# A change to a kernel

A Trainium2 kernel in raw Bass. Each change is traced through the code before it is run; then its result is given, and at the end why.

## The inputs

From the reference program:

~~~python
D_MODEL = 1024
BATCH = 1
SEQ = 512
DEPTH = 2
DEC_BATCH = 8
DEC_SEQ = 1
PAST_LEN = 512
PAGE_SIZE = 128
N_EVEN = (DEPTH + 1) // 2
N_ODD = DEPTH // 2
RMS_EPS = 1e-6
NEG = -1e30
HEAD_DIM = 64
A_HEADS = 8
A_WIDTH = A_HEADS * HEAD_DIM
A_BRANCHES = ((128, 1), (512, 4), (2048, 16))
A_MAX_WINDOW = 2048
A_KEYS = 128
A_BLOCK = 128
POOL_WINDOWS = (2, 4, 8, 16)
POOL_GROUPS = 4
POOL_WIDTH = D_MODEL - A_WIDTH
POOL_GROUP_DIM = POOL_WIDTH // POOL_GROUPS
POOL_HIST = max(POOL_WINDOWS) - 1
EVEN_IN = 3 * A_WIDTH + POOL_WIDTH
EVEN_MIX = A_WIDTH + POOL_WIDTH
GDN_HEADS = 8
GDN_DK = 128
GDN_DV = 128
GDN_QK = GDN_HEADS * GDN_DK
GDN_VW = GDN_HEADS * GDN_DV
GDN_CONV_CH = 2 * GDN_QK + GDN_VW
CONV_WIDTH = 4
GDN_CHUNK = 64
ODD_IN = GDN_CONV_CH + GDN_VW + 2 * GDN_HEADS
FFN_HIDDEN = -(-8 * D_MODEL // (3 * 256)) * 256
kernel_name = 'hybrid_dilated_pool_gdn_decoder_step'
F32 = jnp.float32
~~~

The reference program's inputs, by name, type and shape:

~~~text
x_prompt: float32 [1, 512, 1024]
x_sample: float32 [8, 1, 1024]
state_a_k: float32 [1, 8, 512, 8, 64]
state_a_v: float32 [1, 8, 512, 8, 64]
state_pool: float32 [1, 8, 15, 512]
state_conv: float32 [1, 8, 3, 3072]
state_gdn: float32 [1, 8, 8, 128, 128]
norm_mix: float32 [2, 1024]
norm_ffn: float32 [2, 1024]
w_in_a: float32 [1, 1024, 2048]
w_out_a: float32 [1, 1024, 1024]
w_pool: float32 [1, 4, 128, 128]
pool_scale: float32 [1, 512]
w_in_c: float32 [1, 1024, 4112]
w_conv_c: float32 [1, 4, 3072]
a_log_c: float32 [1, 8]
dt_bias_c: float32 [1, 8]
norm_out_c: float32 [1, 128]
w_out_c: float32 [1, 1024, 1024]
w_ffn_gate: float32 [2, 1024, 2816]
w_ffn_up: float32 [2, 1024, 2816]
w_ffn_down: float32 [2, 2816, 1024]
norm_final: float32 [1024]
~~~

## The kernel

This version passes the check below. Parts that the changes do not touch are left out, as marked.

~~~python
import math
from contextlib import ExitStack
import concourse.bass as bass
import numpy as np
from concourse import mybir
F32 = mybir.dt.float32
F32R = mybir.dt.float32r
ALU = mybir.AluOpType
ACT = mybir.ActivationFunctionType
AX = mybir.AxisListType
P = 128
D_MODEL = 1024
SEQ = 512
NS = 8
T = SEQ + NS
TH = T // 2
KD = D_MODEL // P
HEADS = 8
HD = 64
A_W = HEADS * HD
PAST = 512
POOL_HIST = 15
POOL_WINDOWS = (2, 4, 8, 16)
QB = SEQ // P
FFN = 2816
FT = FFN // P
PARTS = (8, 8, 6)
GH = 8
CONV = 4
# ... lines 30 to 37 left out
N_IN_A = 0
N_OUT_A = N_IN_A + 16
N_FFN0 = N_OUT_A + KD
N_FFN = 2 * FT + KD * len(PARTS)
N_IN_C = N_FFN0 + N_FFN
# ... lines 43 to 45 left out
BLOCK = KD * P
IN_A_TILES = [4 * r + t for r in (3, 2, 1, 0) for t in range(4)]
C_ID = 0
# ... lines 49 to 88 left out
def decode_table():
    dist = [PAST - t for t in range(PAST - KEYS_A, PAST)] + [PAST - 4 * r for r in range(KEYS_B)] + [0]
    rows = [[8.0 * (log_count(d) - slope(h) * d) for d in dist] for _ in range(NS) for h in range(HEADS)]
    return np.asarray(rows, np.float32)
def pool_table():
    rows = [[1.0 / min(t + 1, w) for t in range(SEQ)] + [1.0 / w] * NS for w in POOL_WINDOWS]
    return np.broadcast_to(np.asarray(rows, np.float32).reshape(1, -1), (P, len(rows) * T)).copy()
def select_table():
    return np.repeat(np.eye(NS, dtype=np.float32), P, 1)
# ... lines 98 to 107 left out
    def done(self, name, instruction):
        assert self.names[name] == self.n % len(self.names), (name, self.n)
        self.n += 1
        instruction.then_inc(self.sem, 1)
def build(nc, a, o):
    ctx = ExitStack()
    with ctx:
        def sem(name):
            return ctx.enter_context(nc.semaphore(name))
        def sb(name, cols, dt=F32, stack=ctx):
            shape = [P, *cols] if isinstance(cols, (list, tuple)) else [P, cols]
            return stack.enter_context(nc.sbuf_tensor(name, shape, dt))
# ... lines 120 to 123 left out
        wconv = sb("wconv", [CONV, 3 * GH])
# ... lines 125 to 128 left out
        w_hi = sb("w_hi", [2, BLOCK], F32R)
        w_lo = sb("w_lo", [2, BLOCK], F32R)
# ... lines 131 to 137 left out
        h_hi = sb("h_hi", [KD, T], F32R)
        h_lo = sb("h_lo", [KD, T], F32R)
# ... lines 140 to 143 left out
        with ExitStack() as s:
# ... lines 145 to 151 left out
            prod = sb("prod", [2, A_W], F32, s)
# ... lines 153 to 176 left out
        with ExitStack() as s:
            zc = sb("zc", [3, CONV - 1 + T], F32, s)
            y = sb("y", [3, T], F32, s)
            delta = sb("delta", G_END, F32, s)
            chist = sb("chist", [3 * GH, NS, CONV - 1], F32, s)
            cprod = sb("cprod", [3 * GH, NS], F32, s)
            rows = sb("rows", T, F32, s)
            acol = sb("acol", 4, F32, s)
            tokcols = sb("tokcols", [QB, 64], F32, s)
            z_rows = sb("z_rows", [3, P], F32, s)
            with ExitStack() as s1:
                wab_hi = sb("wab_hi", [KD, 64], F32R, s1)
                wab_lo = sb("wab_lo", [KD, 64], F32R, s1)
                crow = sb("crow", 3 * GH * P, F32, s1)
                ctmp = sb("ctmp", [3 * GH, NS], F32, s1)
                wab_raw = sb("wab_raw", [KD, 2 * GH], F32, s1)
                wab_pad = sb("wab_pad", [KD, 64], F32, s1)
                ab = sb("ab", T, F32, s1)
# ... lines 195 to 235 left out
        acc = ctx.enter_context(nc.psum_tensor("acc", [P, 4, 512], F32))
        aux = ctx.enter_context(nc.psum_tensor("aux", [P, 4, 512], F32))
# ... lines 238 to 254 left out
        ident = const[:, C_ID:C_ID + P]
# ... lines 256 to 263 left out
        w_hi_made, w_lo_made = sem("w_hi_made"), sem("w_lo_made")
        acc_full = sem("acc_full")
        acc_read = sem("acc_read")
        h_hi_made, h_lo_made, sq_made, ss_added = (sem(n) for n in ("h_hi_made", "h_lo_made", "sq_made", "ss_added"))
        ss_clear, ss_full, ln_made, rstd_made = (sem(n) for n in ("ss_clear", "ss_full", "ln_made", "rstd_made"))
        silu_made, gu_made, g_hi_made, g_lo_made = (sem(n) for n in ("silu_made", "gu_made", "g_hi_made", "g_lo_made"))
# ... lines 270 to 272 left out
        delta_in, crow_in, wab_in, acol_in, s_read, s_stored, st_stored, zr_stored = (
# ... lines 274 to 333 left out
        for g in range(4):
            pool_att += [f"run{g}{n}{x}" for n in range(g + 1) for x in "ab"] + [f"mean{g}", f"pool{g}"]
# ... lines 336 to 346 stand in the diff
            "pe": ["tail_q", "tail_k"],
            "act": ["tap_q", "tap_k", "silu_q", "silu_k", "silu_g"],
            "dve": ["z_q"] + taps("q") + ["z_k"] + taps("k"),
        }.items()}
        ga = {e: Steps(sem(f"heads_a_{e}"), n) for e, n in {
            "pe": ["gc", "beta", "ss_q", "tail_v", "ss_k", "kk", "t_turned", "p1", "t1", "p2", "u1", "t2", "p3", "u2", "t3",
# ... lines 353 to 360 left out
        gb = {e: Steps(sem(f"heads_b_{e}"), n) for e, n in {
# ... lines 362 to 375 left out
        def _(sp):
            def load(n, slot, src, kt=KD):
                if not isinstance(n, int) or n >= 2:
                    sp.wait_ge(w_lo_made, n - 1)
                sp.dma_start(w_raw[:, slot, 0:kt * P].rearrange("p (k m) -> p k m", m=P), src).then_inc(w_loaded[slot], 16)
            for b in range(QB):
                sp.dma_start(x_tok[:, b], a["x_prompt"][0, b * P:(b + 1) * P, :]).then_inc(x_in[b], 16)
# ... lines 383 to 388 left out
            sp.wait_ge(acc_full, N_OUT_A)
            sp.dma_start(o["pool_sample"][0, :, 0:POOL_HIST - 1, :], a["state_pool"][0, :, 1:POOL_HIST, :]).then_inc(copied, 16)
            sp.dma_start(o["conv_sample"][0, :, 0:CONV - 2, :], a["state_conv"][0, :, 1:CONV - 1, :]).then_inc(copied, 16)
            def cached(dst, src, b0, signal):
                cache = src[0, b0:b0 + 4].rearrange("b t h d -> t b (h d)")
                sp.dma_start(dst[:, :, 0, :], cache[PAST - KEYS_A:PAST]).then_inc(signal, 16)
                sp.dma_start(dst[0:KEYS_B, :, 1, :], cache[0:PAST - KEYS_A:4]).then_inc(signal, 16)
            def own_row(dst, r, b0, signal):
                for b in range(4):
                    sp.dma_start(dst[KEYS_B:KEYS_B + 1, b, 1, :], z_tok[b0 + b:b0 + b + 1, r, :]).then_inc(signal, 16)
            sp.wait_ge(at["dve"].sem, at["dve"].at("z_kept"))
# ... lines 400 to 403 left out
            sp.wait_ge(at["dve"].sem, at["dve"].at("sum_b3"))
            cached(ck, a["state_a_k"], 4, ck2_in)
            own_row(ck, 1, 4, self2_in)
            sp.wait_ge(at["dve"].sem, at["dve"].at(f"sum_b{NS - 1}"))
# ... lines 408 to 433 left out
            def turn(it, ahead=None, a_on=True, b_on=True):
# ... lines 435 to 452 left out
                if b_on:
                    sp.wait_ge(b_dve.sem, b_dve.at(f"s{QB - 1}", it - 2))
                    sp.dma_start(gdn_prompt, state[:]).then_inc(st_stored, 16)
                if ahead:
                    load(N_IN_C + 4 * it + 5, 1, ahead[1])
                if b_on:
                    sp.wait_ge(b_dve.sem, b_dve.at("s_new", it - 2))
                    sp.dma_start(gdn_sample, s_in[:]).then_inc(s_stored, 16)
# ... lines 461 to 474 left out
            for b in range(QB + 1):
                sp.wait_ge(fin["dve"].sem, fin["dve"].at(f"y_tok{b}"))
                if b < QB:
                    sp.dma_start(o["y_prompt"][0, b * P:(b + 1) * P, :], y_tok[:, b]).then_inc(y_stored, 16)
                else:
                    sp.dma_start(o["y_sample"].rearrange("b t d -> (b t) d"), y_tok[0:NS, b]).then_inc(y_stored, 16)
            sp.wait_ge(y_stored, 16 * (QB + 1))
            sp.wait_ge(stored, 16 * 5)
            for q in range(2):
                sp.wait_ge(k_stored[q], 32)
            sp.wait_ge(copied, 16 * (2 * NS + 2))
            sp.wait_ge(s_stored, 16 * GH)
            sp.wait_ge(st_stored, 16 * GH)
            sp.wait_ge(zr_stored, 32 * GH)
        @block.tensor
        def _(pe):
            def product(n, slot, kt, xh, xl, hi_at=None, lo_at=None):
                if not isinstance(n, int) or n >= 2:
                    pe.wait_ge(acc_read, n - 1)
                pe.wait_ge(w_hi_made, n + 1)
                for part, (w, x, ready) in enumerate(((w_hi, xh, hi_at), (w_hi, xl, lo_at), (w_lo, xh, None))):
                    if part == 2:
                        pe.wait_ge(w_lo_made, n + 1)
                    for k in range(kt):
                        if ready:
                            pe.wait_ge(*ready(k))
                        for b in range(2):
                            last = nc.tensor.matmul(acc[:, 2 * slot + b, 0:TH], w[:, slot, k * P:(k + 1) * P],
                                                    x[:, k, b * TH:(b + 1) * TH], start=part == 0 and k == 0,
                                                    stop=part == 2 and k == kt - 1)
                last.then_inc(acc_full, 1)
            def norm_sum(k):
                pe.wait_ge(ss_added, KD * (k + 1))
                for b in range(2):
                    mm = nc.tensor.matmul(aux[:, b, 0:TH], ones, ssum[:, b * TH:(b + 1) * TH], start=True, stop=True)
                mm.then_inc(ss_full, 1)
# ... lines 511 to 520 stand in the diff
                        product(base + 2 * i, 0, kt, g_hi, g_lo, lambda j: (g_hi_made, g_base + j + 1), lambda j: (g_lo_made, g_base + j + 1))
                        product(base + 2 * i + 1, 1, kt, g_hi, g_lo)
                    base += KD
                    g_base += kt
# ... lines 525 to 530 left out
            for m in range(KD):
                tr = nc.tensor.transpose(aux[:, 2, m * NS:(m + 1) * NS], xs_tok[0:NS, m * P:(m + 1) * P], ident[0:NS, 0:NS])
            U.done("xs", tr)
            for m in range(KD):
                if m >= 2:
                    pe.wait_ge(up["dve"].sem, up["dve"].at(f"x{m - 2}"))
                for b in range(QB):
                    if m == 0:
                        pe.wait_ge(x_in[b], 16)
# ... lines 540 to 546 stand in the diff
                pe.wait_ge(dve_at.sem, dve_at.at(("u_kept", "histT", "v_kept0", "v_kept1")[t]))
                for b in range(QB):
                    tr = nc.tensor.transpose(aux[:, 2 + t % 2, b * P:(b + 1) * P], zT[:, 8 + t, b * P:(b + 1) * P], ident)
                A.done(f"v_turned{t}", tr)
            def turn_k(t):
                pe.wait_ge(acc_read, 9 + t)
# ... lines 553 to 556 left out
                for b in range(QB):
                    tr = nc.tensor.transpose(aux[:, 2 + t % 2, b * P:(b + 1) * P], zT[:, 4 + t, b * P:(b + 1) * P], ident)
                A.done(f"k_turned{t}", tr)
            def pool_product(g):
                pe.wait_ge(at["pool"].sem, at["pool"].at(f"pool{g}"))
                pe.wait_ge(dve_at.sem, dve_at.at(f"tail_p{g}"))
                if g == 0:
                    pe.wait_ge(pool_in, 32)
                    pe.wait_ge(rstd_made, 1)
                else:
                    pe.wait_ge(dve_at.sem, dve_at.at(f"pool_lo{g - 1}"))
                for b in range(2):
                    mm = nc.tensor.matmul(auxv(0)[:, b], wpool[:, g], pooled[:, g % 2, b * TH:(b + 1) * TH], start=True, stop=True)
# ... lines 570 to 575 stand in the diff
                    for t in range(4):
                        tr = nc.tensor.transpose(aux[0:POOL_HIST + NS, 2, t * P:(t + 1) * P], zT[:, 12 + t, SEQ - POOL_HIST:T], ident)
                    A.done("u_turned", tr)
                    pe.wait_ge(hist_in, 16)
                    for g in range(4):
                        tr = nc.tensor.transpose(aux[:, 3, g * 120:(g + 1) * 120], hist_rows[0:120, g * P:(g + 1) * P], ident[0:120, 0:120])
# ... lines 582 to 588 left out
            pe.wait_ge(acc_read, 16)
            for r in range(3):
                for t in range(4):
                    tr = nc.tensor.transpose(acc[0:NS, r, t * P:(t + 1) * P], zT[:, 4 * r + t, SEQ:T], ident)
# ... lines 593 to 603 left out
            def turn_probs(h, b):
# ... lines 605 to 613 left out
                for k in range(b + 1):
                    tr = nc.tensor.transpose(aux[:, 2, k * P:(k + 1) * P], prob[:, h % 2, off + k * P:off + (k + 1) * P], ident)
# ... lines 616 to 658 left out
            for h in range(HEADS + 1):
# ... lines 660 to 667 left out
                if h:
                    weigh(h - 1, QB - 1)
                    if h % 2 == 0:
                        t = h // 2 - 1
                        pe.wait_ge(dve_at.sem, dve_at.at(f"o{h - 1}"))
                        for b in range(QB):
                            tr = nc.tensor.transpose(aux[:, 2, b * P:(b + 1) * P], o_tok[:, b], ident)
                        A.done(f"o_turned{t}", tr)
            pe.wait_ge(act_at.sem, act_at.all())
            pe.wait_ge(dve_at.sem, dve_at.all())
            for n in range(KD):
# ... lines 679 to 692 stand in the diff
                pe.wait_ge(h_lo_made, KD * 3)
                for k in range(KD):
                    for b in range(2):
# ... lines 696 to 720 stand in the diff
                ha, hb = it - 1, it - 2
                def wait(steps, name, h):
                    pe.wait_ge(steps.sem, steps.at(name, h))
                def weights_product(j):
                    if g_on and (a_on or j >= 12):
                        if j == 6 and a_on:
                            wait(ga["dve"], "z_v", ha)
                        if j in (12, 18):
                            wait(gg["dve"], "z_q" if j == 12 else "z_k", it)
                        product_sixth(N_IN_C + 4 * it + j // 6, j // 6 % 2, j % 6)
                def tail_rows(stage, h, name, n, zslot, slot):
                    pe.wait_ge(acc_read, n + 1)
# ... lines 733 to 741 left out
                def turned(name, bank, src):
                    for c in range(QB):
                        tr = nc.tensor.transpose(aux[:, bank, c * P:(c + 1) * P], src(c), ident)
# ... lines 745 to 770 left out
                def chunk_k(c):
                    if b_on:
                        wait(gb["dve"], f"s{c - 1}", hb)
                        B.done(f"ks{c}", nc.tensor.matmul(aux[:, 2, 0:P], kbg[:, c * P:(c + 1) * P], state[:], start=True, stop=True))
                def chunk_v(c):
                    if b_on:
                        if c:
                            wait(gb["dve"], f"r{c}", hb)
# ... lines 779 to 881 left out
                if a_on:
                    if b_on:
                        wait(gb["dve"], "s_new", hb)
# ... lines 885 to 902 left out
            for e in ("dve", "act"):
                pe.wait_ge(gb[e].sem, gb[e].all(GH))
# ... lines 905 to 910 left out
            for b in range(QB + 1):
                rows_b = P if b < QB else NS
                pe.wait_ge(fd.sem, fd.at(f"y{KD - 1}") if b < 2 else fd.at(f"y_tok{b - 2}"))
                for m in range(KD):
                    tr = nc.tensor.transpose(acc[0:rows_b, m // 4 + 2 * (b % 2), (m % 4) * P:(m % 4 + 1) * P], y_fin[:, m, b * P:b * P + rows_b], ident)
                Z.done(f"y{b}", tr)
        @block.scalar
        def _(act):
            def convert(n, slot, turn):
                act.wait_ge(w_loaded[slot], 16 * turn + 16)
                if not isinstance(n, int) or n >= 2:
                    act.wait_ge(acc_full, n - 1)
                nc.scalar.activation(w_hi[:, slot], w_raw[:, slot], ACT.Copy).then_inc(w_hi_made, 1)
            def gamma(k, m):
                return column(par, KD * NORM_ROWS[k] + m)
            def norm_tile(k, m, slot, x_sem, x_at):
# ... lines 927 to 930 left out
                if k < 4:
                    nc.scalar.activation(h_hi[:, m], xT[:, m], ACT.Copy, scale=gamma(k, m)).then_inc(h_hi_made, 1)
                nc.scalar.activation(sq[:, slot], xT[:, m], ACT.Square).then_inc(sq_made, 1)
            def norm_factor(k):
                nc.scalar.preload_act_table_set("natural_log_exp_and_others")
                act.wait_ge(ss_full, k + 1)
                nc.scalar.activation(halves(rstd), auxv(0), ACT.Ln, bias=eps_col, scale=1.0 / D_MODEL).then_inc(ln_made, 1)
# ... lines 938 to 955 stand in the diff
                        for s in range(2):
                            n = base + 2 * i + s
                            if not last:
                                convert(n + 1, 1 - s, base // 2 + i + s)
                            if part == 2:
                                norm_tile(k + 1, 2 * i + s, s, acc_read, n + 1)
# ... lines 962 to 975 left out
            nc.scalar.preload_act_table_set("natural_log_exp_and_others")
            convert(0, 0, 0)
# ... lines 978 to 987 stand in the diff
                        act.wait_ge(pe_at.sem, pe_at.at(f"pooled{x}"))
                        A.done(name, nc.scalar.activation(halves(g_hi[:, 4 + x]), auxv(0), ACT.Copy, scale=par[:, 40 + x:41 + x]))
# ... lines 990 to 1020 left out
            for n in range(KD):
                convert(N_OUT_A + n + 1, (n + 1) % 2, (N_OUT_A + n + 1) // 2)
# ... lines 1023 to 1033 stand in the diff
            R.done("exp_sp", nc.scalar.activation(abt[32:40, 1], abt[32:40, 1], ACT.Exp))
            act.wait_ge(R.sem, R.at("exp_sp"))
            R.done("ln_sp", nc.scalar.activation(abt[32:40, 1], abt[32:40, 1], ACT.Ln, bias=one_col[32:40]))
            R.done("exp_a", nc.scalar.activation(acol[32:40, 2:3], acol[32:40, 0:1], ACT.Exp))
            G, A, B = gg["act"], ga["act"], gb["act"]
            def turn(it, g_on, a_on, b_on):
# ... lines 1040 to 1050 left out
                def v_new(c):
                    if b_on:
                        wait(gb["pe"], f"v{c}", hb)
                        if c:
                            wait(gb["pe"], f"s{c - 1}", hb)
                        B.done(f"v{c}", nc.scalar.activation(vnew[:], aux[:, 2, P:2 * P], ACT.Copy))
                def last_tap(stage, name, r, h, zslot, n):
                    act.wait_ge(acc_read, n + 1)
# ... lines 1059 to 1061 left out
                def silu(stage, name, h, out):
                    wait(ga["dve"] if name == "v" else gg["dve"], f"tap_{name}3", h)
# ... lines 1064 to 1076 left out
                if a_on:
                    wait(gg["act"], "silu_k", ha)
# ... lines 1079 to 1111 left out
                if b_on:
                    wait(B, "oT", hb)
                    wait(gb["dve"], "do", hb)
                    B.done("o_sq", nc.scalar.activation(osq, yo[:], ACT.Square))
                to_t(3)
                if b_on:
                    wait(gb["pe"], "osum", hb)
                    B.done("o_ln", nc.scalar.activation(halves(ors), auxv(1), ACT.Ln, bias=eps_col, scale=1.0 / P))
                    wait(B, "o_ln", hb)
# ... lines 1121 to 1129 left out
                if a_on:
                    wait(ga["dve"], "kbg", ha)
                    if b_on:
                        wait(gb["pe"], "dx", hb)
# ... lines 1134 to 1137 left out
                if b_on:
                    wait(gb["dve"], "og", hb)
                    apart(act)
                    B.done("g_hi", nc.scalar.activation(g_hi[:, hb], yo[:], ACT.Copy))
                if g_on:
                    act.wait_ge(acc_read, n0 + 3)
# ... lines 1144 to 1159 left out
        def _(dve):
            def convert(n, slot):
                dve.wait_ge(w_hi_made, n + 1)
                nc.vector.tensor_tensor(w_lo[:, slot], w_raw[:, slot], w_hi[:, slot].bitcast(F32), ALU.subtract).then_inc(w_lo_made, 1)
            def norm_tile(k, m, x_sem=None, x_at=None):
# ... lines 1165 to 1167 left out
                nc.vector.scalar_tensor_tensor(h_lo[:, m], xT[:, m], column(par, KD * NORM_ROWS[k] + m), h_hi[:, m].bitcast(F32),
                                               ALU.mult, ALU.subtract).then_inc(h_lo_made, 1)
            def add_to_stream(n, m, slot):
                dve.wait_ge(acc_full, n + 1)
                nc.vector.tensor_tensor(halves(xT[:, m]), accv(slot), halves(xT[:, m]), ALU.add).then_inc(acc_read, 1)
            def scaled(out, n, slot):
# ... lines 1174 to 1184 stand in the diff
                        dve.wait_ge(silu_made, g + 1)
                        dve.wait_ge(acc_read, n + 2)
# ... lines 1187 to 1192 stand in the diff
                        for s in range(2):
                            convert(base + 2 * i + s + 1, 1 - s)
                            add_to_stream(base + 2 * i + s, 2 * i + s, s)
                            if part == 2:
# ... lines 1197 to 1208 left out
            U.done("wconv", nc.vector.tensor_copy(wconv[:].rearrange("p i t -> p (i t)"), aux[:, 3, 64:160]))
# ... lines 1210 to 1213 left out
                U.done(f"x{m}", nc.vector.tensor_copy(xT[:, m, 0:SEQ], aux[:, m % 2]))
            dve.wait_ge(U.sem, U.all())
# ... lines 1216 to 1221 stand in the diff
                w = POOL_WINDOWS[g]
                A.done(f"tail{g}", nc.vector.tensor_reduce(tail[:], histT[:, g, :, POOL_HIST - (w - 1):POOL_HIST], AX.X, ALU.add))
                dve.wait_ge(A.sem, A.at(f"tail{g}"))
                A.done(f"tail_sum{g}", nc.vector.tensor_tensor(tail[:], tail[:], zT[:, 12 + g, SEQ:T], ALU.add))
                dve.wait_ge(A.sem, A.at(f"tail_sum{g}"))
                if g >= 2:
                    dve.wait_ge(pe_at.sem, pe_at.at(f"pooled{g - 2}"))
# ... lines 1229 to 1235 stand in the diff
                    A.done("u_kept", nc.vector.tensor_copy(u_tok[0:23], aux[0:23, 2]))
                    dve.wait_ge(pe_at.sem, pe_at.at("hist_turned"))
# ... lines 1238 to 1252 left out
            def samples(h, b):
                if (h, b) in spread_at:
# ... lines 1255 to 1263 left out
                    for x in range(2):
                        if n:
                            dve.wait_ge(A.sem, A.at(f"sum_{'ab'[x]}{n - 1}"))
                        A.done(f"prod_{'ab'[x]}{n}", nc.vector.tensor_tensor(prod[0:ext[x], x], acc[0:ext[x], n % 2], ck[0:ext[x], n % 4, x], ALU.mult))
                    for x in range(2):
                        dve.wait_ge(A.sem, A.at(f"prod_{'ab'[x]}{n}"))
                        A.done(f"sum_{'ab'[x]}{n}", nc.vector.tensor_reduce(
                            dec_s[0:ext[x], x, n * HEADS:(n + 1) * HEADS], prod[0:ext[x], x].rearrange("p (h d) -> p h d", d=HD), AX.X, ALU.add))
# ... lines 1272 to 1333 left out
            for n in range(KD):
                convert(N_OUT_A + n + 1, (n + 1) % 2)
                add_to_stream(N_OUT_A + n, n, n % 2)
                norm_tile(1, n)
            ffn(1, N_FFN0, 0)
# ... lines 1339 to 1360 stand in the diff
            R.done("beta1", nc.vector.tensor_scalar(abt[0:8, 0], abt[0:8, 0], 1.0, None, ALU.add))
            own(R, "beta1")
            own(ppool, "rows_zero")
            R.done("beta", nc.vector.reciprocal(rows[0:8], abt[0:8, 0]))
            dve.wait_ge(acol_in, 32)
            R.done("dt", nc.vector.tensor_scalar(abt[32:40, 0], ab[32:40], acol[32:40, 1:2], None, ALU.add))
            own(R, "dt")
            R.done("abs", nc.vector.scalar_tensor_tensor(abt[32:40, 1], abt[32:40, 0], -1.0, abt[32:40, 0], ALU.mult, ALU.min))
            own(pact, "ln_sp")
            R.done("sp", nc.vector.scalar_tensor_tensor(abt[32:40, 2], abt[32:40, 0], 0.0, abt[32:40, 1], ALU.max, ALU.add))
            own(pact, "exp_a")
            R.done("nega", nc.vector.tensor_scalar(acol[32:40, 3:4], acol[32:40, 2:3], -1.0, None, ALU.mult))
            own(R, "nega")
# ... lines 1374 to 1381 stand in the diff
                ha, hb = it - 1, it - 2
                n0 = N_IN_C + 4 * it
                def wait(steps, name, h):
                    dve.wait_ge(steps.sem, steps.at(name, h))
                def chunk_col(row):
                    return tokcols[:, :, bass.ds(row + ha, 1)].to_broadcast([P, QB, P])
                def chunks(x):
                    return x[:, 0:SEQ].rearrange("p (c m) -> p c m", m=P)
                def conv(stage, name, r, h, zslot, taps=range(CONV - 1)):
                    if taps[0] == 0:
                        wait(ga["act"] if name == "v" else gg["act"], f"tap_{name}", h)
# ... lines 1393 to 1398 left out
                def rows_out(stage, name, r, h, slot):
                    wait(ga["pe"] if name == "v" else gg["pe"], f"tail_{name}", h)
# ... lines 1401 to 1419 left out
                def new_state(c):
                    if not b_on:
                        return
                    wait(gb["pe"], f"s{c}", hb)
                    if c == 0:
                        B.done("s0", nc.vector.tensor_copy(state[:], aux[:, 2, 2 * P:3 * P]))
                    else:
                        wait(B, f"s{c - 1}", hb)
                        B.done(f"s{c}", nc.vector.scalar_tensor_tensor(state[:], state[:], sm[:, 6, c:c + 1], aux[:, 2, 2 * P:3 * P], ALU.mult, ALU.add))
                def residue(c):
                    if b_on:
                        wait(gb["pe"], f"ks{c}", hb)
# ... lines 1432 to 1440 left out
                if a_on:
                    wait(ga["pe"], "beta", ha)
# ... lines 1443 to 1493 left out
                if b_on:
# ... lines 1495 to 1497 left out
                    wait(B, "dv", hb)
                    B.done("dqk", nc.vector.tensor_tensor(sm[:, 3], sm[:, 2], aux[:, 2, 2 * NS:3 * NS], ALU.mult))
                    wait(B, "dqk", hb)
# ... lines 1501 to 1508 left out
                if b_on:
                    wait(gb["pe"], "dv_turned", hb)
# ... lines 1511 to 1514 left out
                if b_on:
                    wait(B, "d_rows", hb)
# ... lines 1517 to 1524 left out
                if b_on:
                    wait(gb["pe"], "outer", hb)
                    wait(gb["pool"], "s_decayed", hb)
                    B.done("s_new", nc.vector.tensor_tensor(s_in[:].rearrange("p b m -> p (b m)"), s_in[:].rearrange("p b m -> p (b m)"),
                                                            aux[:, 2:4].rearrange("p a t -> p (a t)"), ALU.add))
                if b_on:
                    wait(gb["act"], "o_rs", hb)
                    B.done("on", nc.vector.scalar_tensor_tensor(yo[:], yo[:], par[:, 44:45], ors, ALU.mult, ALU.mult))
                    wait(B, "on", hb)
# ... lines 1534 to 1555 left out
                if g_on:
                    convert(n0 + 4, 0)
                if b_on:
                    wait(gb["act"], "g_hi", hb)
                    B.done("g_lo", nc.vector.tensor_tensor(g_lo[:, hb], yo[:], g_hi[:, hb].bitcast(F32), ALU.subtract))
                    dve.wait_ge(st_stored, 16 * (it - 1))
            turn(0, True, False, False)
            own(ppool, "ip_ones")
            turn(1, True, True, False)
            with dve.Fori(2, GH) as it:
                turn(it, True, True, True)
            turn(GH, False, True, True)
            turn(GH + 1, False, False, True)
            with dve.Fori(0, KD // 2) as i:
# ... lines 1570 to 1575 left out
            dve.wait_ge(rstd_made, 5)
            dve.wait_ge(acc_read, N_ALL)
# ... lines 1578 to 1584 left out
        def _(pool):
            def add_squares(k):
                if k:
                    pool.wait_ge(ss_full, k)
                nc.gpsimd.memset(ssum[:], 0.0).then_inc(ss_clear, 1)
                pool.wait_ge(ss_clear, k + 1)
                def add(i):
                    for s in range(2):
                        before = KD * k + 2 * i + s
                        pool.wait_ge(sq_made, before + 1)
                        if k or s or not isinstance(i, int):
                            pool.wait_ge(ss_added, before)
                        nc.gpsimd.tensor_tensor(ssum[:], ssum[:], sq[:, s], ALU.add).then_inc(ss_added, 1)
                add(0)
                with pool.Fori(1, KD // 2) as i:
                    add(i)
# ... lines 1601 to 1611 left out
            for g in range(4):
                pool.wait_ge(acc_read, g + 1)
                src = zT[:, 12 + g]
                for n in range(g + 1):
                    dst, s = run[:, n % 2], 1 << n
# ... lines 1617 to 1640 left out
            pool.wait_ge(acc_full, N_OUT_A + 1)
            for q in range(2):
                pool.wait_ge(k_stored[q], 32)
            pool.wait_ge(stored, 16 * 5)
            pool.dma_start(delta[:], a["delta_table"]).then_inc(delta_in, 16)
            pool.dma_start(crow[0:3 * NS], a["state_conv"][0].rearrange("b i c -> (b i) c")).then_inc(crow_in, 16)
# ... lines 1647 to 1662 stand in the diff
            def turn(it, a_on, b_on):
                ha, hb = it - 1, it - 2
                def wait(steps, name, h):
# ... lines 1666 to 1670 left out
                if a_on:
                    if b_on:
                        wait(ga["pe"], "beta", hb)
# ... lines 1674 to 1687 left out
                if b_on:
                    pool.wait_ge(s_read, 16 * hb + 16)
                    wait(gb["pe"], "dx", hb)
# ... lines 1691 to 1727 left out
~~~

## The check

Each version is built for the chip and then run in the instruction-level simulator with its race detector on. The run must end, and the outputs must be finite and agree with the reference within bounds. A version can fail by a data race, a semaphore race, a deadlock, NaN or inf, wrong values, a read of memory that it has not written, or a refusal by the build. The simulator fills memory that was never written with NaN and refuses most reads of bytes that still belong to an earlier tile. The race detector takes semaphore waits and drains, with what follows from them, as order. Queue order serves between TensorE's matmuls and transposes, except in the row-tile case below; on another engine it does not order a compute instruction's write after an earlier compute instruction's read, whatever the distance. It also counts as data races, when nothing orders them, two engines on one PSUM bank and 32-partition quadrant, reads included; two matmuls from different row tiles of one tiling mode into one bank and quadrant; and two Pool instructions in which different Q7 cores both read or both write the same 16 partitions, the cores being counted from each operand's start partition. A wait on an engine's compute instruction covers its earlier compute instructions. Most reads of SBUF or PSUM bytes last written under another tensor's name are refused, padding included.

## Change 1, to the kernel above

~~~diff
--- before.py
+++ after.py
@@ -336,11 +336,11 @@
         at = {e: Steps(sem(f"mix_{e}"), n) for e, n in
               {"pe": pe_att, "dve": dve_att, "act": act_att, "pool": pool_att}.items()}
         pre = {e: Steps(sem(f"pre_{e}"), n) for e, n in {
-            "pe": ["chist0", "chist1", "ab", "rows_turned"],
+            "pe": ["ab", "chist0", "chist1", "rows_turned"],
             "act": ["wab_hi", "exp_b", "exp_sp", "ln_sp", "exp_a"],
-            "dve": ["wab_lo", "chist0", "chist1", "prod0", "prod1", "sum1", "prod2", "sum2", "ab",
-                    "beta1", "beta", "dt", "abs", "sp", "nega", "g", "cum", "tokcols"],
-            "pool": ["zc", "wab_zero", "wab_pad_b", "wab_pad_a", "rows_zero", "ip_ones"],
+            "dve": ["wab_lo", "ab", "beta1", "beta", "dt", "abs", "sp", "nega", "g", "cum",
+                    "chist0", "chist1", "prod0", "prod1", "sum1", "prod2", "sum2", "tokcols"],
+            "pool": ["wab_zero", "wab_pad_b", "wab_pad_a", "rows_zero", "zc", "ip_ones"],
         }.items()}
         taps = lambda r: [f"tap_{r}{i}" for i in range(4)]
         gg = {e: Steps(sem(f"heads_g_{e}"), n) for e, n in {
@@ -511,10 +511,12 @@
             def normed(k):
                 return {"hi_at": lambda kt: (h_hi_made, KD * k + kt + 1), "lo_at": lambda kt: (h_lo_made, KD * k + kt + 1)}
             def ffn(k, base, g_base):
+                product(base, 0, KD, h_hi, h_lo, **normed(k))
                 norm_sum(k)
-                for kt in PARTS:
-                    with pe.Fori(0, kt) as i:
-                        product(base + 2 * i, 0, KD, h_hi, h_lo, **normed(k))
+                product(base + 1, 1, KD, h_hi, h_lo)
+                for part, kt in enumerate(PARTS):
+                    with pe.Fori(0 if part else 1, kt) as i:
+                        product(base + 2 * i, 0, KD, h_hi, h_lo)
                         product(base + 2 * i + 1, 1, KD, h_hi, h_lo)
                     base += 2 * kt
                     with pe.Fori(0, KD // 2) as i:
@@ -540,7 +542,6 @@
                     tr = nc.tensor.transpose(aux[:, m % 2, b * P:(b + 1) * P], x_tok[:, b, m * P:(m + 1) * P], ident)
                 U.done(f"x{m}", tr)
             pe.wait_ge(up["dve"].sem, up["dve"].at(f"x{KD - 1}"))
-            norm_sum(0)
             A, dve_at, act_at = at["pe"], at["dve"], at["act"]
             def turn_v(t):
                 pe.wait_ge(acc_read, 5 + t)
@@ -570,6 +571,8 @@
                 A.done(f"pooled{g}", mm)
             for n in range(16):
                 product(N_IN_A + n, n % 2, KD, h_hi, h_lo, **(normed(0) if n == 0 else {}))
+                if n == 0:
+                    norm_sum(0)
                 if n == 4:
                     pe.wait_ge(acc_read, 4)
                     pe.wait_ge(up["dve"].sem, up["dve"].all())
@@ -679,14 +682,25 @@
                 product(N_OUT_A + n, n % 2, KD, g_hi, g_lo)
             ffn(1, N_FFN0, 0)
             R = pre["pe"]
+            G, A, B = gg["pe"], ga["pe"], gb["pe"]
+            def product_sixth(n, slot, j):
+                if j == 0:
+                    pe.wait_ge(acc_read, n - 1)
+                    pe.wait_ge(w_hi_made, n + 1)
+                if j == 4:
+                    pe.wait_ge(w_lo_made, n + 1)
+                w, x = ((w_hi, h_hi), (w_hi, h_lo), (w_lo, h_hi))[j // 2]
+                for k in range(4 * (j % 2), 4 * (j % 2) + 4):
+                    if isinstance(n, int) and n == N_IN_C and j < 4:
+                        pe.wait_ge(*normed(2)["hi_at" if j < 2 else "lo_at"](k))
+                    for b in range(2):
+                        last = nc.tensor.matmul(acc[:, 2 * slot + b, 0:TH], w[:, slot, k * P:(k + 1) * P],
+                                                x[:, k, b * TH:(b + 1) * TH], start=j == 0 and k == 0, stop=j == 5 and k == KD - 1)
+                if j == 5:
+                    last.then_inc(acc_full, 1)
+            for j in range(6):
+                product_sixth(N_IN_C, 0, j)
             norm_sum(2)
-            pe.wait_ge(rstd_made, 3)
-            pe.wait_ge(crow_in, 16)
-            for half in range(2):
-                for t in range(12):
-                    tile = 12 * half + t
-                    tr = nc.tensor.transpose(aux[:, half, t * 24:(t + 1) * 24], crow[0:24, tile * P:(tile + 1) * P], ident[0:24, 0:24])
-                R.done(f"chist{half}", tr)
             pe.wait_ge(pre["dve"].sem, pre["dve"].at("wab_lo"))
             for w, x, part in ((wab_hi, h_hi, 0), (wab_hi, h_lo, 1), (wab_lo, h_hi, 2)):
                 pe.wait_ge(h_hi_made, KD * 3)
@@ -696,25 +710,18 @@
                         mm = nc.tensor.matmul(aux[0:64, 2 + b, 0:TH], w[:, k], x[:, k, b * TH:(b + 1) * TH],
                                               start=part == 0 and k == 0, stop=part == 2 and k == KD - 1)
             R.done("ab", mm)
-            G, A, B = gg["pe"], ga["pe"], gb["pe"]
-            def product_sixth(n, slot, j):
-                if j == 0:
-                    pe.wait_ge(acc_read, n - 1)
-                    pe.wait_ge(w_hi_made, n + 1)
-                if j == 4:
-                    pe.wait_ge(w_lo_made, n + 1)
-                w, x = ((w_hi, h_hi), (w_hi, h_lo), (w_lo, h_hi))[j // 2]
-                for k in range(4 * (j % 2), 4 * (j % 2) + 4):
-                    for b in range(2):
-                        last = nc.tensor.matmul(acc[:, 2 * slot + b, 0:TH], w[:, slot, k * P:(k + 1) * P],
-                                                x[:, k, b * TH:(b + 1) * TH], start=j == 0 and k == 0, stop=j == 5 and k == KD - 1)
-                if j == 5:
-                    last.then_inc(acc_full, 1)
-            for j in range(12):
-                product_sixth(N_IN_C + j // 6, j // 6, j % 6)
+            pe.wait_ge(rstd_made, 3)
+            pe.wait_ge(crow_in, 16)
+            for half in range(2):
+                for t in range(12):
+                    tile = 12 * half + t
+                    tr = nc.tensor.transpose(aux[:, half, t * 24:(t + 1) * 24], crow[0:24, tile * P:(tile + 1) * P], ident[0:24, 0:24])
+                R.done(f"chist{half}", tr)
+            for j in range(6):
+                product_sixth(N_IN_C + 1, 1, j)
             pe.wait_ge(pre["dve"].sem, pre["dve"].at("cum"))
             for c in range(QB):
-                tr = nc.tensor.transpose(aux[:, 0, c * 64:(c + 1) * 64], rows[0:64, c * P:(c + 1) * P], ident[0:64, 0:64])
+                tr = nc.tensor.transpose(aux[:, 2, c * 64:(c + 1) * 64], rows[0:64, c * P:(c + 1) * P], ident[0:64, 0:64])
             R.done("rows_turned", tr)
             pe.wait_ge(pre["dve"].sem, pre["dve"].at("tokcols"))
             def turn(it, g_on, a_on, b_on):
@@ -938,18 +945,24 @@
                 act.wait_ge(ln_made, k + 1)
                 nc.scalar.activation(rstd[:], rstd[:], ACT.Exp, scale=-0.5).then_inc(rstd_made, 1)
             def ffn(k, base, g_base):
+                convert(base + 1, 1, base // 2)
                 norm_factor(k)
                 nc.scalar.preload_act_table_set("silu_and_others")
                 for part, kt in enumerate(PARTS):
-                    with act.Fori(0, kt) as i:
+                    def gate_up(i, converted=False):
                         n = base + 2 * i
-                        convert(n + 1, 1, base // 2 + i)
+                        if not converted:
+                            convert(n + 1, 1, base // 2 + i)
                         act.wait_ge(acc_read, n + 1)
                         nc.scalar.activation(gate_s[:], gate_n[:], ACT.Silu).then_inc(silu_made, 1)
                         convert(n + 2, 0, base // 2 + i + 1)
                         act.wait_ge(gu_made, g_base + i + 1)
                         apart(act)
                         nc.scalar.activation(g_hi[:, i], gu[:], ACT.Copy).then_inc(g_hi_made, 1)
+                    if part == 0:
+                        gate_up(0, True)
+                    with act.Fori(0 if part else 1, kt) as i:
+                        gate_up(i)
                     base += 2 * kt
                     g_base += kt
                     def down(i, last):
@@ -978,10 +991,12 @@
             act.wait_ge(up["dve"].sem, up["dve"].at("par"))
             for m in range(KD):
                 norm_tile(0, m, m % 2, up["dve"].sem, up["dve"].at(f"x{m}"))
+            convert(N_IN_A + 1, 1, 0)
             norm_factor(0)
             A, pe_at, dve_at = at["act"], at["pe"], at["dve"]
             for n in range(16):
-                convert(N_IN_A + n + 1, (n + 1) % 2, (n + 1) // 2)
+                if n:
+                    convert(N_IN_A + n + 1, (n + 1) % 2, (n + 1) // 2)
                 for name in in_a_act.get(n - 1, []):
                     x = int(name[-1])
                     if name.startswith("pool_hi"):
@@ -1023,11 +1038,11 @@
                 norm_tile(1, n, n % 2, acc_read, N_OUT_A + n + 1)
             ffn(1, N_FFN0, 0)
             R = pre["act"]
-            norm_factor(2)
             pre_dve = pre["dve"]
             act.wait_ge(pre["pool"].sem, pre["pool"].at("wab_pad_a"))
             R.done("wab_hi", nc.scalar.activation(wab_hi[:], wab_pad[:], ACT.Copy))
             convert(N_IN_C + 1, 1, N_IN_C // 2)
+            norm_factor(2)
             act.wait_ge(pre_dve.sem, pre_dve.at("ab"))
             R.done("exp_b", nc.scalar.activation(abt[0:8, 0], ab[0:8], ACT.Exp, scale=-1.0))
             act.wait_ge(pre_dve.sem, pre_dve.at("abs"))
@@ -1174,11 +1189,13 @@
                 dve.wait_ge(acc_full, n + 1)
                 nc.vector.tensor_tensor(halves(out), accv(slot), halves(rstd), ALU.mult).then_inc(acc_read, 1)
             def ffn(k, base, g_base):
+                convert(base + 1, 1)
                 dve.wait_ge(rstd_made, k + 1)
                 for part, kt in enumerate(PARTS):
-                    with dve.Fori(0, kt) as i:
+                    def gate_up(i, converted=False):
                         n, g = base + 2 * i, g_base + i
-                        convert(n + 1, 1)
+                        if not converted:
+                            convert(n + 1, 1)
                         scaled(gate_n, n, 0)
                         convert(n + 2, 0)
                         scaled(up_n, n + 1, 1)
@@ -1187,6 +1204,10 @@
                         nc.vector.tensor_tensor(gu[:], up_n[:], gate_s[:], ALU.mult).then_inc(gu_made, 1)
                         dve.wait_ge(g_hi_made, g + 1)
                         nc.vector.tensor_tensor(g_lo[:, i], gu[:], g_hi[:, i].bitcast(F32), ALU.subtract).then_inc(g_lo_made, 1)
+                    if part == 0:
+                        gate_up(0, True)
+                    with dve.Fori(0 if part else 1, kt) as i:
+                        gate_up(i)
                     base += 2 * kt
                     g_base += kt
                     with dve.Fori(0, KD // 2 - 1) as i:
@@ -1216,6 +1237,7 @@
             convert(0, 0)
             for m in range(KD):
                 norm_tile(0, m)
+            convert(N_IN_A + 1, 1)
             dve.wait_ge(rstd_made, 1)
             A, pe_at, act_at, pool_at = at["dve"], at["pe"], at["act"], at["pool"]
             def tail_means(g):
@@ -1229,7 +1251,8 @@
                 A.done(f"tail_p{g}", nc.vector.scalar_tensor_tensor(pooled[:, g % 2, SEQ:T], tail[:], 1.0 / w, zT[:, 12 + g, SEQ:T], ALU.mult, ALU.subtract))
                 dve.wait_ge(A.sem, A.at(f"tail_p{g}"))
             for n in range(16):
-                convert(N_IN_A + n + 1, (n + 1) % 2)
+                if n:
+                    convert(N_IN_A + n + 1, (n + 1) % 2)
                 scaled(zT[:, IN_A_TILES[n]], N_IN_A + n, n % 2)
                 if n == 4:
                     dve.wait_ge(pe_at.sem, pe_at.at("u_turned"))
@@ -1339,22 +1362,10 @@
             R, ppe, pact, ppool = pre["dve"], pre["pe"], pre["act"], pre["pool"]
             def own(steps, name, turn=0):
                 dve.wait_ge(steps.sem, steps.at(name, turn))
-            dve.wait_ge(rstd_made, 3)
             own(pact, "wab_hi")
             R.done("wab_lo", nc.vector.tensor_tensor(wab_lo[:], wab_pad[:], wab_hi[:].bitcast(F32), ALU.subtract))
-            for half in range(2):
-                own(ppe, f"chist{half}")
-                R.done(f"chist{half}", nc.vector.tensor_copy(chist[:, 12 * half:12 * half + 12].rearrange("p t b i -> p (t b i)"), aux[:, half, 0:288]))
-            own(R, "chist1")
             convert(N_IN_C + 1, 1)
-            for i in range(CONV - 1):
-                dst = cprod if i == 0 else ctmp
-                if i == 2:
-                    own(R, "sum1")
-                R.done(f"prod{i}", nc.vector.tensor_tensor(dst[:], chist[:, :, :, i], wconv[:, i].unsqueeze(2).to_broadcast([P, 3 * GH, NS]), ALU.mult))
-                if i:
-                    own(R, f"prod{i}")
-                    R.done(f"sum{i}", nc.vector.tensor_tensor(cprod[:], cprod[:], ctmp[:], ALU.add))
+            dve.wait_ge(rstd_made, 3)
             own(ppe, "ab")
             R.done("ab", nc.vector.tensor_tensor(halves(ab[0:64]), aux[0:64, 2:4, 0:TH], halves(rstd[0:64]), ALU.mult))
             own(pact, "exp_b")
@@ -1374,8 +1385,20 @@
             R.done("g", nc.vector.tensor_scalar(abt[32:40, 0], abt[32:40, 2], acol[32:40, 3:4], None, ALU.mult))
             own(R, "g")
             R.done("cum", nc.vector.tensor_tensor_scan(rows[32:40], delta[32:40, G_KEEP:G_KEEP + T], abt[32:40, 0], 0.0, ALU.mult, ALU.add))
+            for half in range(2):
+                own(ppe, f"chist{half}")
+                R.done(f"chist{half}", nc.vector.tensor_copy(chist[:, 12 * half:12 * half + 12].rearrange("p t b i -> p (t b i)"), aux[:, half, 0:288]))
+            own(R, "chist1")
+            for i in range(CONV - 1):
+                dst = cprod if i == 0 else ctmp
+                if i == 2:
+                    own(R, "sum1")
+                R.done(f"prod{i}", nc.vector.tensor_tensor(dst[:], chist[:, :, :, i], wconv[:, i].unsqueeze(2).to_broadcast([P, 3 * GH, NS]), ALU.mult))
+                if i:
+                    own(R, f"prod{i}")
+                    R.done(f"sum{i}", nc.vector.tensor_tensor(cprod[:], cprod[:], ctmp[:], ALU.add))
             own(ppe, "rows_turned")
-            R.done("tokcols", nc.vector.tensor_copy(tokcols[:].rearrange("p c m -> p (c m)"), aux[:, 0, 0:256]))
+            R.done("tokcols", nc.vector.tensor_copy(tokcols[:].rearrange("p c m -> p (c m)"), aux[:, 2, 0:256]))
             G, A, B = gg["dve"], ga["dve"], gb["dve"]
             identity = ident.unsqueeze(1).to_broadcast([P, QB, P])
             def turn(it, g_on, a_on, b_on):
@@ -1647,16 +1670,16 @@
             pool.dma_start(wab_raw[:], w_in_c[:, 4 * QK:].rearrange("(k p) m -> p k m", p=P)).then_inc(wab_in, 16)
             pool.dma_start(acol[32:40, 0:1], a["a_log_c"].rearrange("o h -> h o")).then_inc(acol_in, 16)
             pool.dma_start(acol[32:40, 1:2], a["dt_bias_c"].rearrange("o h -> h o")).then_inc(acol_in, 16)
-            add_squares(2)
-            pool.wait_ge(acc_read, N_IN_C)
-            pool.wait_ge(g_lo_made, FT)
-            R.done("zc", nc.gpsimd.memset(zc[:, :, 0:CONV - 1], 0.0))
             R.done("wab_zero", nc.gpsimd.memset(wab_pad[:], 0.0))
             pool.wait_ge(wab_in, 16)
             pool.wait_ge(R.sem, R.at("wab_zero"))
             R.done("wab_pad_b", nc.gpsimd.tensor_copy(wab_pad[:, :, 0:GH], wab_raw[:, :, 0:GH]))
             R.done("wab_pad_a", nc.gpsimd.tensor_copy(wab_pad[:, :, 32:32 + GH], wab_raw[:, :, GH:2 * GH]))
             R.done("rows_zero", nc.gpsimd.memset(rows[:], 0.0))
+            add_squares(2)
+            pool.wait_ge(acc_read, N_IN_C)
+            pool.wait_ge(g_lo_made, FT)
+            R.done("zc", nc.gpsimd.memset(zc[:, :, 0:CONV - 1], 0.0))
             pool.wait_ge(pre["dve"].sem, pre["dve"].all())
             R.done("ip_ones", nc.gpsimd.tensor_copy(ip[:].rearrange("p n c m -> p (n c) m"), ident.unsqueeze(1).to_broadcast([P, (NL - 1) * QB, P])))
             A, B = ga["pool"], gb["pool"]
~~~

### Trace

1. The hunks in order.
- Steps lists of `pre`: PE becomes ab, chist0, chist1, rows_turned. DVE moves the chist/prod/sum group after cum. Pool moves `zc` from 1st to 5th.
- PE `ffn`: products base and base+1 are peeled around `norm_sum`; acc banks 0-3, aux banks 0-1.
- PE start: `norm_sum(0)` moves behind product 0.
- PE, layer c: `product_sixth` moves up; product N_IN_C runs before `norm_sum(2)`, then ab, then chist, then product N_IN_C+1; rows_turned goes to aux bank 2.
- ACT: `convert(base + 1)` goes before `norm_factor`, the first `gate_up` is peeled, `convert(N_IN_A + 1)` is peeled, and `norm_factor(2)` goes behind wab_hi.
- DVE: the same peeling; the chist work goes after cum; tokcols reads aux bank 2.
- Pool: wab_pad and rows are written before `add_squares(2)`; the `zc` memset comes after it.

2. Is each `done` order equal to its list? PE: "ab", "chist0", "chist1", "rows_turned". DVE: wab_lo, ab, beta1, beta, dt, abs, sp, nega, g, cum, chist0, chist1, prod0, prod1, sum1, prod2, sum2, tokcols, 18 in both. Pool: wab_zero, wab_pad_b, wab_pad_a, rows_zero, zc, ip_ones. The name assertion holds everywhere.

3. Can the peeled FFN stall? Take base = N_FFN0 = 24.
- Product 24 waits acc_read 23 and w_hi_made 25. The loop before it ends with `convert(N_OUT_A + n + 1, ...)` at n = 7, which is convert 24.
- Product 25 waits acc_read 24 and w_hi_made 26. ACT convert 25 uses slot 1 and waits `w_loaded[1]` at 16*12+16 and acc_full 24, given by product 23. DVE convert 25 then waits w_hi_made 26. Neither needs rstd.
- `norm_sum` waits only ss_added between the two products.
- At i = 0 `gate_up(0, True)` skips convert 25, does 26, and reads both slots. Fori(1, 8) starts at n = 26 with convert 27. A middle trip, i = 4, has n = 32 and converts 33 and 34. The last, i = 7, has n = 38 and converts 39 and 40, the first down tile. The PE loop from 1 gives products 26..39. Every count is made once.
- w_lo slot 1 is rewritten only after w_hi_made 26, behind acc_full 24, so product 23 has finished with it.

4. The start. ACT and DVE convert tile 1 once, and `if n:` skips it at n = 0. PE wrote aux 0-1 with x transposes, and `up["dve"].at(f"x{KD - 1}")` is awaited before `norm_sum(0)`. The first reader of rstd waits `rstd_made, 1`. Product 0 waits its normed tiles. No cycle appears.

5. Layer c on PE. Product 62, if N_IN_C = 24 + 2*22 + 24 - 24 were right, needs checking: N_FFN = 44 + 8*3 = 68, so N_IN_C = 92. Product 92 waits acc_read 91, w_hi_made 93 and, per k, the h tiles of norm 2. ACT convert 93 waits acc_full 92, from product 91. It comes before `norm_factor(2)`, so nothing circles. wab_hi waits wab_pad_a, which Pool now reaches before any norm-2 square. wab_lo waits wab_hi, ab waits wab_lo.

6. PSUM. `norm_sum(2)` writes aux 0-1, read by ACT Ln. chist writes those banks after `rstd_made, 3`, and Exp follows `ln_made`. ab fills aux 2-3. While DVE reads those, PE writes chist in aux 0-1, other banks. rows_turned writes aux 2 after "cum", which follows DVE's "ab" read. DVE reads aux 2 for tokcols after "rows_turned". PE's next use waits "tokcols", which also covers the chist reads. No bank conflict.

7. Pool's early writes. Could wab_pad or rows lie over FFN buffers still in use? Some allocations are left out, so addresses are not known. delta, crow, wab_raw and acol are neighbours in the same stack and are filled at the same early point, behind `pool.wait_ge(acc_full, N_OUT_A + 1)`. Product 16 is behind `act_at.all()` and `dve_at.all()`, so attention is finished. The printed lines do not show an overlap with the FFN; this stays open but weak.

8. Which waits covered the moved `zc` memset? Before the change `zc` was Pool step 1. ACT's wait on `wab_pad_a` (step 4) and DVE's `own(ppool, "rows_zero")` (step 5) both covered it. Now wab_pad_a is step 3, rows_zero is step 4, and `zc` is step 5. The same two waits stop short of it.

9. Does another signal cover it? After `R.done("zc", ...)` Pool waits for all of pre["dve"] and then does ip_ones. The pre["dve"] wait runs from DVE to Pool, the wrong direction. `add_squares(2)` increments ss_added before the memset, so rstd_made 3 does not cover it either. The only later count is ip_ones, and DVE awaits it in `own(ppool, "ip_ones")` after `turn(0, True, False, False)`.

10. Is the memory read in turn 0? The memset writes `zc[:, :, 0:CONV - 1]`, the three zero columns before the T token columns. Turn 0 has g_on true, whose DVE steps are z_q, tap_q0..3, z_k, tap_k0..3. `conv` has taps 0, 1, 2 by default; its body is left out, but a four-wide causal convolution over a [3, 3 + T] row must take columns 0..2 for its first taps. Its printed wait, `wait(... gg["act"], f"tap_{name}", h)`, leads to ACT, which awaited only wab_pad_a of Pool. PE waits on "cum" and "tokcols", which carry only rows_zero. Pool's own turns, the a and b stages, begin after ip_ones.

11. So Pool's write of the zero columns and DVE's read of them in turn 0 have no path between them, whichever finishes first in time. Turn 1 is fine, being after ip_ones. A left-out wait on "zc" itself could close this, but none is among the added lines, and the earlier order had no need for one.

12. Weighing. Counts, PSUM banks and the tile pipeline close. The moved `zc` memset has lost both of its covering waits, and the detector judges by order, not by time, so this holds on every schedule. In time the memset probably lands first, so values would be right; NaN is unlikely. The forecast is a data race on zc's pad columns between Pool's memset and DVE's first taps in turn 0.

Verdict before the run: it fails with a data race (chance of passing: 8 in 100).

### Result

The version failed with a data race.

~~~text
RaceCondition: Single-core race (core 0)
READ(zc) without proper synchronization with prior op WRITE(zc) which is Pool instruction #85, but this READ is only synchronized with Pool instructions through #84.
Prior Instruction I-9425 :  PL Memset wait:S[g_lo_made]>=22 out=[dt.float32@zc_set:[[1569, 128], [523, 3], [1, 3]]] mode=Const constant=0  update:S[pre_pool]++1
Current Instruction I-8185 : DVE TensorScalarPtr wait:S[heads_g_act]>=1 out=[dt.float32@y_set:[[1560, 128], [1, 512]]] in=[dt.float32@zc_set:[[1569, 128], [1, 512]], dt.float32@wconv_set:[[96, 128], [1, 1]], dt.float32@y_set:[[1560, 128], [1, 512]]] op0=AluOpType.mult reverse0=False op1=AluOpType.add reverse1=False apply_transpose=False is_tensor_scalar_addr=False is_scalar_tensor_tensor=True is_tensor_tensor_scan=False negate_second_output=False  update:S[heads_g_dve]++1
~~~

## Trying a fix

Steps 8 to 11 found this fault. Pool #85, I-9425, is the `zc` memset; DVE I-8185, the first tap, is ordered only through #84, `rows_zero`. A repair must make DVE await `zc`; before `tokcols`, that wait also precedes Pool's `ip_ones`.

~~~diff
--- before.py
+++ after.py
@@ -1398,4 +1398,5 @@
                     own(R, f"prod{i}")
                     R.done(f"sum{i}", nc.vector.tensor_tensor(cprod[:], cprod[:], ctmp[:], ALU.add))
+            own(ppool, "zc")
             own(ppe, "rows_turned")
             R.done("tokcols", nc.vector.tensor_copy(tokcols[:].rearrange("p c m -> p (c m)"), aux[:, 2, 0:256]))
~~~

The new wait for five Pool steps orders the memset before every tap of turn 0. Pool reaches `zc` after the norm-2 squares and the FFN counts, all given before DVE passes `rstd_made` 3, so no cycle arises. `ip_ones` waits for all DVE steps and therefore increments after the new wait. No list changes. The remaining risk is a second lost ordering in a left-out body of turn 0 or later. Chance of passing: 88 in 100.

The patched version passed the check.

The run confirms that awaiting `zc` on DVE removes the race; the patched version was not run on a chip. The patch cures the fault. It gives up the overlap of the `zc` memset with DVE's `tokcols` copy; a wait directly before `turn(0, True, False, False)` would also mend it and keep that overlap. The cause's "#84, `rows_zero`" is false: `add_squares(2)` lies between `rows_zero` and `zc`, and #84 is its last add. "A repair must make DVE await `zc`" is too strict: an order through another engine, or a place for the memset before a Pool step that DVE already awaits, could also order it before the tap.

## Why change 1 failed

The deciding rule comes from the message and the Trainium skill's architecture page: engines run in parallel and only semaphores order them. Before the change the memset came first in the `pre["pool"]` list, so every named wait on a later step covered it, without naming it. A chip has no order here either, so a late memset would give wrong taps. How often is not run.

The trace in hindsight. Steps 8 and 9 decided it, by recounting the Pool steps and finding both covering waits short of `zc`.

Step 10 is false in "which carry only rows_zero". "cum" follows DVE's `dve.wait_ge(rstd_made, 3)`, hence `norm_sum(2)` and `ss_added` at 24, which is Pool work after `rows_zero`. The same step's "which awaited only wab_pad_a of Pool" is false too: ACT's `norm_factor(2)` waits `ss_full` at 3, which PE gives only after `ss_added` at 24. The memset stays uncovered all the same.

Step 5 opens with a false number: "Product 62" is wrong, and the sum beside it gives 68, not 62. The step then drops both for the right N_IN_C = 92. Converts 39 and 40 at i = 7 and the 18 DVE steps hold when recounted.

Step 10 inferred the reading columns from the left-out body of `conv`; the message confirms a DVE read of `zc`. Step 7 is false in "in the same stack": `delta` and `acol` are allocated in `s`, `crow` and `wab_raw` in the nested `s1`. Its doubt over addresses rested on left-out allocations. The patched version keeps those early Pool writes and passed, which settles it for the simulator only.

To carry over. When an instruction is moved later in its engine's counted step list, find every wait on a later step that used to cover it, and check that each access on another engine that must follow it is still ordered after its new place, by a wait for a count at or past that place or by a chain of other signals that starts there or later.
